# A change to a kernel

A Trainium2 kernel in raw Bass. Each change is traced through the code before it is run; then its result is given, and at the end why.

## The inputs

From the reference program:

~~~python
D_MODEL = 2048
BATCH = 1
SEQ = 512
DEPTH = 1
DEC_BATCH = 8
DEC_SEQ = 1
PAST_LEN = 512
PAGE_SIZE = 128
ATTN_HEADS = 8
ATTN_HEAD_DIM = 128
IDX_HEADS = 16
IDX_HEAD_DIM = 64
TOPK_MAX = 256
Q_BLOCK = 128
RET_HEADS = 8
RET_DK = 128
RET_DV = 128
RET_CHUNK = 128
ROPE_BASE = 10000.0
D_FF = 4 * D_MODEL
EPS = 1e-6
MIX_WIDTH = ATTN_HEADS * ATTN_HEAD_DIM + RET_HEADS * RET_DV
PROJ_SPLITS = (ATTN_HEADS * ATTN_HEAD_DIM, ATTN_HEAD_DIM, ATTN_HEAD_DIM,
               IDX_HEADS * IDX_HEAD_DIM, IDX_HEAD_DIM, IDX_HEADS,
               RET_HEADS * RET_DK, RET_HEADS * RET_DK, RET_HEADS * RET_DV, RET_HEADS * RET_DV)
PROJ_WIDTH = sum(PROJ_SPLITS)
kernel_name = 'dsa_retention_parallel_hybrid_step'
_drawn_inputs = setup_inputs
def setup_inputs(seed: int = 0) -> dict:
    key = jax.random.key(seed)
    ks = jax.random.split(key, 17)
    n_pages = PAST_LEN // PAGE_SIZE
    used = DEC_BATCH * n_pages
    n_pool = used + max(1, used // 4)
    f32 = jnp.float32
    gamma = 1.0 - jnp.exp2(-5.0 - jnp.arange(RET_HEADS, dtype=f32))
    ret_std = jnp.sqrt(1.0 / (1.0 - gamma ** 2)) * (RET_DK ** -0.5)
    page_table = jax.random.permutation(ks[6], n_pool)[:used].reshape(DEC_BATCH, n_pages).astype(jnp.int32)
    return {
        'x_prompt': jax.random.normal(ks[0], (BATCH, SEQ, D_MODEL), f32),
        'x_sample': jax.random.normal(ks[1], (DEC_BATCH, DEC_SEQ, D_MODEL), f32),
        'cache_k': jax.random.normal(ks[2], (n_pool, PAGE_SIZE, ATTN_HEAD_DIM), f32),
        'cache_v': jax.random.normal(ks[3], (n_pool, PAGE_SIZE, ATTN_HEAD_DIM), f32),
        'cache_idx_k': jax.random.normal(ks[4], (n_pool, PAGE_SIZE, IDX_HEAD_DIM), f32),
        'state_ret': jax.random.normal(ks[5], (DEC_BATCH, RET_HEADS, RET_DK, RET_DV), f32) * ret_std[None, :, None, None],
        'page_table': page_table,
        'norm1_g': 1.0 + 0.02 * jax.random.normal(ks[7], (D_MODEL,), f32),
        'w_in': jax.random.normal(ks[8], (D_MODEL, PROJ_WIDTH), f32) * (D_MODEL ** -0.5),
        'idx_k_norm_g': 1.0 + 0.02 * jax.random.normal(ks[9], (IDX_HEAD_DIM,), f32),
        'idx_k_norm_b': 0.02 * jax.random.normal(ks[10], (IDX_HEAD_DIM,), f32),
        'w_out': jax.random.normal(ks[11], (MIX_WIDTH, D_MODEL), f32) * (MIX_WIDTH ** -0.5),
        'norm2_g': 1.0 + 0.02 * jax.random.normal(ks[12], (D_MODEL,), f32),
        'w_up': jax.random.normal(ks[13], (D_MODEL, D_FF), f32) * (D_MODEL ** -0.5),
        'w_down': jax.random.normal(ks[14], (D_FF, D_MODEL), f32) * (D_FF ** -0.5),
        'final_norm_g': 1.0 + 0.02 * jax.random.normal(ks[15], (D_MODEL,), f32),
    }
def setup_inputs(seed=0):
    import zlib
    import numpy as np
    out = dict(_drawn_inputs(seed))
    spreads = {}
    factors = {'norm2_g': 3.364, 'final_norm_g': 2.733}
    for name, (base, spread) in spreads.items():
        noise = np.random.default_rng([zlib.crc32(name.encode()), seed]).standard_normal(out[name].shape)
        drawn = base * np.exp(spread * noise) if base else spread * noise
        out[name] = __import__('jax').numpy.asarray(drawn.astype(out[name].dtype))
    for name, factor in factors.items():
        out[name] = (out[name] * factor).astype(out[name].dtype)
    return out
~~~

## The kernel

This version passes the check below. Parts that the changes do not touch are left out, as marked.

~~~python
from contextlib import ExitStack, contextmanager
import concourse.bass as bass
from concourse import mybir
P = 128
D = 2048
KT = D // P
NP_, NS = 512, 8
T = NP_ + NS
HT = T // 2
QB = NP_ // P
NH = 8
IH, ID = 16, 64
# ... lines 13 to 48 left out
class Chain:
# ... lines 50 to 62 left out
    def loop(self, count, per):
        at, n = self.at, self.n
        with self.eng.Fori(0, count) as i:
            self.at, self.n = at + i * per, n
            yield i
            assert self.n - n == per, f"{self.n - n} steps in a round, not {per}"
        self.at, self.n = at, n + count * per
def build(nc, x_prompt, x_sample, cache_k, cache_v, cache_idx_k, state_ret, page_table, norm1_g, w_in,
# ... lines 71 to 73 left out
    with ctx:
# ... lines 75 to 79 left out
        a_hi = at("a_hi", 0, [P, KT, T], F32R)
        a_lo = at("a_lo", 33280, [P, KT, T], F32R)
# ... lines 82 to 85 left out
        mix = at("mix", M0, [P, KT, T])
# ... lines 87 to 92 left out
        qa = at("qa", R0 + 16640, [P, NH, T])
# ... lines 94 to 104 left out
        rq = at("rq", R0, [P, T])
        rk = at("rk", R0 + 2080, [P, T])
        rv = at("rv", R0 + 4160, [P, T])
# ... lines 108 to 115 left out
        for name, shape, dt, nbytes in (
                ("rb", [P, T], F32, 2080), ("ones", [P, P], F32, 512), ("gcol", [P, 48], F32, 192),
                ("st", [P, 88], F32, 352), ("const", [P, 376], F32, 1504), ("kt", [P, T], F32, 2080),
# ... lines 119 to 124 left out
        rb, ones, gcol, st, const, kt, vtok, vs, kit, wi, am, pt_i = small.values()
# ... lines 126 to 193 left out
        zeta, gamma = const[:, 256:288].rearrange("p (k h) -> p k h", h=NH), const[:, 288:296]
# ... lines 195 to 214 left out
        def done(n):
# ... lines 216 to 284 left out
        (s_t1h, s_t1p, s_t1, s_xb, s_n2, s_n2m, s_n2v, s_n2s, s_nf, s_nfm, s_nfv, s_nfs, s_yt,
         s_yx, s_ye, s_out, s_rn, s_chain) = (
# ... lines 287 to 306 left out
        def _(sp):
# ... lines 308 to 352 left out
            with sp.Fori(0, NH) as i:
# ... lines 354 to 394 left out
            sp.wait_ge(s_rst, 16 * NH + 16)
            sp.wait_ge(s_rso, 16 * NH + 16)
            sp.wait_ge(s_head, NH + 1)
# ... lines 398 to 407 left out
            def load_hidden(c, s):
                if c == 0:
# ... lines 410 to 412 left out
                    else:
                        sp.wait_ge(s_used, done(SLOTS * (UP_GROUPS - 1) + (0, 0, 0, 1, 1, 2, 3)[s]))
                elif c == 1:
                    sp.wait_ge(s_used, done(SLOTS * UP_GROUPS - 1))
                    if s in (4, 5):
                        sp.wait_ge(s_hid, 32 * UP_GROUPS)
                    elif s == 6:
                        sp.wait_ge(s_hcl, UP_GROUPS)
                else:
                    last = UP_GROUPS + DOWN_GROUPS * (c - 1) - 1
                    sp.wait_ge(s_used, done(SLOTS * last + s))
# ... lines 424 to 431 left out
            for g in range(GROUPS):
# ... lines 433 to 437 left out
                elif UP_GROUPS < g < GROUPS - 1:
# ... lines 439 to 461 left out
                    c, gg = divmod(g - UP_GROUPS, DOWN_GROUPS)
                    if c + 1 < CHUNKS:
                        for s in (((0, 1), (2, 3), (4, 5), (6,)) if c else ((), (0, 1, 2), (3, 4), (5, 6)))[gg]:
                            load_hidden(c + 1, s)
            for n, (s, count, tb, half) in enumerate(PIECES):
                sp.wait_ge(s_fin[s], count)
                cols = slice(half * D // 2, (half + 1) * D // 2)
                sp.dma_start(y_p[0, tb * P:(tb + 1) * P, cols], out_t[:, tb, cols]).then_inc(s_out, 16)
            sp.wait_ge(s_fin[1], ACT_PIECES + 1)
            sp.dma_start(y_s.rearrange("b o d -> (b o) d"), out_s[:, :]).then_inc(s_out, 16)
            sp.wait_ge(s_out, 16 * (2 * QB + 1))
        @block.gpsimd
        def _(pool):
            def low(n, four_i=0, cols=P):
                slot, raw = n % RING, n % 2
                pool.wait_ge(s_hi, four_i + n + 1)
                pool.wait_ge(s_raw[raw], 8 * four_i + 16 * (n // 2 + 1))
                for part in (slice(0, 4), slice(4, 8)):
                    last = nc.gpsimd.tensor_tensor(w_lo[:, slot, part, 0:cols], w_raw[:, raw, part, 0:cols],
                                                   w_hi[:, slot, part, 0:cols].bitcast(F32), ALU.subtract)
                last.then_inc(s_lo, 1)
            def low_units(first, last):
                with pool.Fori(0, (last - first) // RING) as i:
                    for u in range(RING):
                        low(first + u, 4 * i)
# ... lines 487 to 493 stand in the diff
            for n in range(unit_of(TILE_OUT) + 4, UNITS):
                low(n)
            def low_slot(g, s, which):
                b, count = blk_of(g, which)
                n = SLOTS * g + s
                pool.wait_ge(s_hi, done(n))
                pool.wait_ge(s_blk[b], count)
                if s == S_W7:
                    pool.wait_ge(s_sum, summed(g, S_W7))
                for part in (slice(0, 4), slice(4, 8)):
                    last = nc.gpsimd.tensor_tensor(w_lo[:, ring(n), part, :], raw[:, b, part, :],
                                                   w_hi[:, ring(n), part, :].bitcast(F32), ALU.subtract)
                last.then_inc(s_lo, 1)
            low_slot(0, 0, "22")
            low_slot(0, 2, "11")
            for g in range(GROUPS):
                low_slot(g, 3, "12")
                low_slot(g, 6, "21")
                if g + 1 < GROUPS:
                    low_slot(g + 1, 0, "22")
                    low_slot(g + 1, 2, "11")
        @block.tensor
        def _(pe):
            def unit(n, slot, hi, lo, out, first, last, k0=0, cols=P, ready=None):
                pe.wait_ge(s_lo, n + 1)
                for k in range(8):
                    if ready:
                        ready(k0 + k)
                    for half in range(2):
                        for part, (w, a) in enumerate(((w_hi, hi), (w_hi, lo), (w_lo, hi))):
                            last_mm = nc.tensor.matmul(
                                out[:, half, :], w[:, slot, k, 0:cols], a[:, k0 + k, half * HT:(half + 1) * HT],
                                start=(first and k == 0 and part == 0), stop=(last and k == 7 and part == 2))
                return last_mm
            def tile(m, m_static, n, base_unit, cols=P, ready=None, between=None):
                out = pair(m_static % 2)[0:cols]
                if m_static >= 2:
                    pe.wait_ge(s_evac, m - 1)
                a = unit(n, base_unit % RING, a_hi, a_lo, out, True, False, 0, cols, ready)
                a.then_inc(s_used, 1)
                if between:
                    between()
                b = unit(n + 1, (base_unit + 1) % RING, a_hi, a_lo, out, False, True, 8, cols, ready)
                b.then_inc(s_used, 1)
# ... lines 538 to 547 stand in the diff
                return nc.tensor.transpose(out, x, ident[0:n, 0:n])
            def mm(out, lhsT, rhs, start=True, stop=True):
                return nc.tensor.matmul(out, lhsT, rhs, start=start, stop=stop, skip_group_check=True)
            pe.wait_ge(s_cst, 16)
            pe.wait_ge(s_xs, 16)
            for f in range(KT):
                last = turn(G[:, 0, f * NS:(f + 1) * NS], xs_in[:, f * P:(f + 1) * P], NS)
            last.then_inc(s_xt, 1)
            pe.wait_ge(s_gr, 48)
            turn(G[:, 1, 0:48], graw[:, :], 48).then_inc(s_gt, 1)
            def turn_x(half, tb):
                pe.wait_ge(s_xh[half][tb], 16)
                for q in range(2 * half, 2 * half + 2):
                    e = 8 * half + 2 * tb + q % 2
                    if e >= 4:
                        pe.wait_ge(s_xr, e - 2)
                    for r in range(4):
                        last = turn(B[:, e % 4, r * P:(r + 1) * P], x_in[:, tb, (4 * q + r) * P:(4 * q + r + 1) * P], P)
                    last.then_inc(s_xt, 1)
            for tb in range(QB):
                turn_x(0, tb)
            turn_x(1, 0)
            turn_x(1, 1)
            def x_split_and_turns(k):
                if k in (1, 2):
# ... lines 573 to 600 left out
            qi_tile(0, between=lambda: turn_tokens(kt, P, 0, 2))
            qi_tile(1, between=turn_kiwi)
# ... lines 603 to 607 left out
            qi_tile(7, between=turn_index_keys)
# ... lines 609 to 674 left out
            tile(TILE_VA, TILE_VA, unit_of(TILE_VA), unit_of(TILE_VA), between=turn_sample_probs)
            pe.wait_ge(s_xd, TAKEN0)
            pe.wait_ge(s_pv, 16 * NS * PAGES)
            for b in range(NS):
                for g in range(PAGES):
                    mm(B[:, 0, NH * b:NH * b + NH], vpages[:, PAGES * b + g, :], pt_s[:, g, NH * b:NH * b + NH],
# ... lines 681 to 684 left out
            with pe.Fori(0, NH) as i:
                m0, n0 = TILE_HEAD + 4 * i, unit_of(TILE_HEAD) + 8 * i
                e0 = 24 * i
                def head_tile(u, between=None):
                    tile(m0 + u, TILE_HEAD + u, n0 + 2 * u, unit_of(TILE_HEAD) + 2 * u, between=between)
# ... lines 690 to 692 left out
                def values_and_scores():
# ... lines 694 to 696 left out
                    for k in range(QB):
                        last = turn(B[:, x, k * P:(k + 1) * P], rv[:, k * P:(k + 1) * P], P)
                    last.then_inc(s_xp, 1)
                    turn(B[0:NS, fill(1), 0:P], rv[:, NP_:T], P).then_inc(s_xp, 1)
# ... lines 701 to 704 left out
                def output_and_decay():
# ... lines 706 to 713 left out
                    for k in range(QB):
                        last = mm(B[:, x, k * P:(k + 1) * P], rk[:, k * P:(k + 1) * P], rq[:, k * P:(k + 1) * P])
                    last.then_inc(s_xp, 1)
                    x = fill(12)
                    for k in range(QB):
                        last = turn(B[:, x, k * P:(k + 1) * P], rk[:, k * P:(k + 1) * P], P)
                    last.then_inc(s_xp, 1)
                    turn(B[0:NS, fill(13), 0:P], rk[:, NP_:T], P).then_inc(s_xp, 1)
                head_tile(0)
                head_tile(1, between=values_and_scores)
# ... lines 724 to 731 left out
                head_tile(3, between=output_and_decay)
# ... lines 733 to 746 left out
                for b in range(NS):
                    last = mm(B[:, x, b:b + 1], rs[:, b, :], rq[:, NP_ + b:NP_ + b + 1])
                last.then_inc(s_xp, 1)
                for n, cols in enumerate((slice(0, NP_), slice(NP_, T))):
                    pe.wait_ge(s_sq, 2 * i + 1 + n)
                    mm(B[:, fill(22 + n), 0:cols.stop - cols.start], ones[:, :], rv[:, cols]).then_inc(s_xp, 1)
            for n, (t, half) in enumerate(((0, 0), (1, 0), (0, 1), (1, 1))):
# ... lines 754 to 756 left out
                unit(n, n % RING, a_hi, a_lo, pair((TILE_OUT + t) % 2), half == 0, half == 1, 8 * half,
# ... lines 758 to 761 left out
            for n, (t, half) in enumerate(((14, 0), (15, 0), (14, 1), (15, 1))):
# ... lines 763 to 765 left out
                unit(n, n % RING, a_hi, a_lo, pair((TILE_OUT + t) % 2), half == 0, half == 1, 8 * half
# ... lines 767 to 811 left out
            def up(g):
                a, x = 3, 4
                split = (pair_split, pair_split, block_split(1, 4), block_split(2, 5), block_split(3, 6), None, None)
                for s in range(SLOTS):
# ... lines 816 to 818 left out
                    elif s == 2 and g:
                        pe.wait_ge(s_td, taken_dve(g - 1, "A3"))
                    elif s == 3:
                        pe.wait_ge(s_ta, taken_act(g, "Y"))
                    elif s == 4:
                        pe.wait_ge(s_ta, taken_act(g, "A1"))
                    elif s == 6:
                        pe.wait_ge(s_ta, taken_act(g, "A2"))
                    if g == 0:
                        if s == 5:
                            pe.wait_ge(s_bld, 7)
                        elif s == 6:
# ... lines 831 to 853 left out
            def down(g):
                c, gg = divmod(g - UP_GROUPS, DOWN_GROUPS)
                for s in range(SLOTS):
# ... lines 857 to 861 left out
                    elif s == 1 and g == UP_GROUPS:
                        pe.wait_ge(s_td, taken_dve(g - 1, "A3"))
                    elif s == 2:
                        pe.wait_ge(s_td, taken_dve(g - 1, "A3"))
                    elif s == 3:
                        pe.wait_ge(s_td, taken_dve(g, "Y"))
                    elif s == 4:
                        pe.wait_ge(s_td, taken_dve(g, "A1"))
                    elif s == 6:
# ... lines 871 to 897 left out
            for n, x in enumerate((sqe[:, 1, :], sqe[:, 0, :], ssum[:, :])):
                if n == 0:
                    pe.wait_ge(s_nf, 1)
                elif n == 1:
# ... lines 902 to 911 left out
        def _(act):
# ... lines 913 to 922 left out
            def token_squares(nth, tb, half):
# ... lines 924 to 928 left out
                act_fn(B[0:n, 2:4, :].rearrange("p a b -> p (a b)") if nth > 5 else
                       G[0:n, 2:4, :].rearrange("p a b -> p (a b)"), x, ACT.Square,
                       accum_out=st[0:n, 5 * half + tb:5 * half + tb + 1]).then_inc(s_ssq, 1)
# ... lines 932 to 938 left out
            for f in range(KT):
# ... lines 940 to 944 left out
                act_fn(a_hi[:, f, :], xr[:, f, :], ACT.Identity, scale=g1[:, f:f + 1]).then_inc(s_a0h, 1)
# ... lines 946 to 949 left out
            act_fn(st[:, 10:15], st[:, 5:10], ACT.Sqrt).then_inc(s_sqrt, 1)
# ... lines 951 to 962 left out
            act_fn(st[:, 10:15], st[:, 5:10], ACT.Sqrt).then_inc(s_lns, 1)
# ... lines 964 to 991 left out
            act_fn(p_s[:, :], p_s[:, :], ACT.Exp, bias=st[0:64, 42:43], accum_out=st[0:64, 43:44]).then_inc(s_exps, 1)
# ... lines 993 to 997 left out
            def mixed(first, last):
                for k in range(first, last):
                    nc.scalar.copy(a_hi[:, k, :], mix[:, k, :]).then_inc(s_t1h, 1)
            def act_head(i, last=False):
                base, i8 = unit_of(TILE_HEAD) + 4, 8 * i
                def swap(m, p):
                    act.wait_ge(s_used, 2 * m + 2)
                    for low, high_ in ((0, 64), (64, 0)):
                        ins = nc.scalar.copy(halves(t2[low:low + 64, :]), G[high_:high_ + 64, 2 * p:2 * p + 2, 0:HT])
                    ins.then_inc(s_swap, 1)
                high(base, i8)
                high(base + 1, i8)
                for b in range(QB):
                    act.wait_ge(s_nm, 4 * i + b + 1)
                    n = slice(QOFF[b], QOFF[b] + P * (b + 1))
                    act_fn(p_h[:, n], p_h[:, n], ACT.Exp, bias=st[:, 25 + b:26 + b],
                           accum_out=st[:, 29 + b:30 + b]).then_inc(s_exp, 1)
                high(base + 2, i8)
                high(base + 3, i8)
                swap(TILE_HEAD + 1 + 4 * i, (TILE_HEAD + 1) % 2)
                high(base + 4, i8)
                high(base + 5, i8)
                act.wait_ge(s_rq, i + 1)
                swap(TILE_HEAD + 2 + 4 * i, TILE_HEAD % 2)
                high(base + 6, i8)
                high(base + 7, i8)
# ... lines 1024 to 1044 stand in the diff
            def h2_scaled(j, u):
                act.wait_ge(s_evac, TILE_OUT + 2 * j + u + 1)
                if u == 0 and j:
                    act.wait_ge(s_tl4, j)
                ins = act_fn(hx[:, u, :], xr[:, 2 * j + u, :], ACT.Identity, scale=g2[:, 2 * j + u:2 * j + u + 1])
                if u:
                    ins.then_inc(s_hx, 1)
# ... lines 1052 to 1059 stand in the diff
                if j < 7:
                    act.wait_ge(s_n2, 2 * j + 3)
                else:
                    act.wait_ge(s_sqx, 2)
                for u in range(2):
                    x = xr[:, 2 * j + u, :]
                    ins = act_fn(x, x, ACT.Identity, scale=g2[:, 2 * j + u:2 * j + u + 1])
                ins.then_inc(s_h2, 1)
            def high_slot(g, s, which=None):
                n = SLOTS * g + s
                act.wait_ge(s_used, done(n - RING))
                if which:
                    b, count = blk_of(g, which)
                    act.wait_ge(s_blk[b], count)
                    if s == S_W7:
                        act.wait_ge(s_sum, summed(g, S_W7))
                    x = raw[:, b, :, :]
                else:
                    act.wait_ge(s_sum, summed(g, s))
                    x = weight_sum(g).rearrange("p (k c) -> p k c", c=P)
                nc.scalar.copy(w_hi[:, ring(n), :, :], x).then_inc(s_hi, 1)
            for j in range(8):
                if j < 7:
                    for u in range(4):
                        high(unit_of(TILE_OUT) + 4 + 4 * j + u)
# ... lines 1085 to 1114 left out
            act.wait_ge(s_used, done(1))
# ... lines 1116 to 1165 left out
            def next_slots(g):
                start_sum(g + 1)
                high_slot(g + 1, 0, "22")
                if is_up(g):
                    act.wait_ge(s_used, done(SLOTS * g + 4))
# ... lines 1171 to 1173 left out
                if g == 0:
                    act.wait_ge(s_n2v, 1)
                    act_fn(st[:, 75:80], st[:, 70:75], ACT.Sqrt).then_inc(s_n2s, 1)
# ... lines 1177 to 1194 left out
            def window(g):
# ... lines 1196 to 1202 left out
                elif prev_up:
# ... lines 1204 to 1206 left out
                elif g:
                    high_slot(g, 4)
                if is_up(g) and g:
                    if g == 1:
                        act.wait_ge(s_rel, 1)
                    act.wait_ge(s_used, done(SLOTS * g + 1))
                    act_fn(hb[:, 2:4, :], Z[:, 4:6, 0:HT], ACT.Identity, scale=-1.0).then_inc(s_ta, 1)
                if g == 1:
                    hidden_squared(0)
                    act.wait_ge(s_used, done(SLOTS * g + 2))
                    nc.scalar.copy(hb[:, 0, :], Z[:, 3, 0:HT]).then_inc(s_ta, 1)
                if g == 0:
                    high_slot(g, 4)
                    block_high(x22_hi[:, :, :], blocks[:, 1, :, HT:T])
                    act.wait_ge(s_used, done(SLOTS * g + 2))
# ... lines 1222 to 1229 left out
                if is_up(g) and g > 1:
                    act.wait_ge(s_used, done(SLOTS * g + 2))
# ... lines 1232 to 1240 left out
                    squared(0)
                    squared(1)
            for g in range(TAIL_GROUP + 1):
                window(g)
            for g in range(TAIL_GROUP + 1, GROUPS):
                tail_window(g)
            rows_of(KT - 4)
            rows_of(KT - 3)
            act.wait_ge(s_lo, lo_pool(GROUPS - 1, S_W7))
            act.wait_ge(s_sum, summed(GROUPS - 1, S_W3))
            act.wait_ge(s_end, 1)
            act_fn(sqe[:, 0, :], xr[:, KT - 2, :], ACT.Square).then_inc(s_sqf, 1)
            rows_of(KT - 2)
            act.wait_ge(s_nfv, 1)
            act_fn(st[:, 75:80], st[:, 70:75], ACT.Sqrt).then_inc(s_nfs, 1)
            rows_of(KT - 1)
            act.wait_ge(s_rn, 1)
            act.wait_ge(s_ye, KT)
            for s, _, tb, half in PIECES:
                if s == 1:
                    x = out_t[:, tb, half * D // 2:(half + 1) * D // 2]
                    act_fn(x, x, ACT.Identity, scale=st[:, 75 + tb:76 + tb]).then_inc(s_fin[1], 1)
            act_fn(out_s[:, :], out_s[:, :], ACT.Identity, scale=st[0:NS, 79:80]).then_inc(s_fin[1], 1)
        @block.vector
# ... lines 1265 to 1272 stand in the diff
                ins = v.tensor_tensor(y, y, t, ALU.mult)
                if done:
                    ins.then_inc(done, 1)
                else:
                    step(ins)
            step(v.memset(ones[:, :], 1.0))
            v.memset(st[:, :], 1.0).then_inc(s_set, 1)
            dve.wait_ge(s_xt, 1)
            v.tensor_copy(xr[:, :, NP_:T], G[:, 0, 0:KT * NS].rearrange("p (f n) -> p f n", n=NS)).then_inc(s_xr, 1)
            dve.wait_ge(s_gt, 1)
            v.tensor_copy(gcol[:, :], G[:, 1, 0:48]).then_inc(s_gc, 1)
            def x_turned(e):
                half, tb, q = e // 8, e % 8 // 2, e // 8 * 2 + e % 2
                dve.wait_ge(s_xt, e + 2)
                v.tensor_copy(xr[:, 4 * q:4 * q + 4, tb * P:(tb + 1) * P],
                              B[:, e % 4, :].rearrange("p (f n) -> p f n", n=P)).then_inc(s_xr, 1)
            for e in range(8):
                x_turned(e)
            dve.wait_ge(s_gc, 1)
            for f in range(KT):
                for e in {1: (8, 9, 10, 11), 2: (12, 13), 3: (14, 15)}.get(f, ()):
                    x_turned(e)
                dve.wait_ge(s_a0h, f + 1)
                v.scalar_tensor_tensor(out=a_lo[:, f, :], in0=xr[:, f, :], scalar=g1[:, f:f + 1],
                                       in1=a_hi[:, f, :].bitcast(F32), op0=ALU.mult, op1=ALU.subtract).then_inc(s_a0, 1)
            dve.wait_ge(s_ssq, 10)
            step(v.tensor_tensor(st[:, 5:10], st[:, 0:5], st[:, 5:10], ALU.add))
            v.tensor_scalar(st[:, 5:10], st[:, 5:10], 1.0 / D, EPS, ALU.mult, ALU.add).then_inc(s_var, 1)
            dve.wait_ge(s_sqrt, 1)
            newton(st[:, 10:15], st[:, 5:10], st[:, 15:20])
            dve.wait_ge(s_cst, 16)
            for tb in range(5):
                last = v.tensor_scalar(rdiag[:, tb, :], ident, st[:, 10 + tb:11 + tb], None, ALU.mult)
# ... lines 1306 to 1330 left out
            ki, mu, var, y5, t5 = ki5[:, :, 0:ID], st[:, 20:25], st[:, 5:10], st[:, 10:15], st[:, 15:20]
# ... lines 1332 to 1341 left out
            step(v.tensor_tensor(xc[:, :, :], ki, spread(mu), ALU.subtract))
            step(v.tensor_tensor(sq5[:, :, :], xc[:, :, :], xc[:, :, :], ALU.mult))
            step(v.tensor_reduce(var, sq5[:, :, :], X, ALU.add))
            step(v.tensor_scalar(var, var, 1.0 / ID, EPS, ALU.mult, ALU.add))
            last = v.tensor_copy(t5, var)
            last.then_inc(s_lnv, 1)
            dve.wait_ge(s_lns, 1)
            newton(y5, var, t5)
# ... lines 1350 to 1420 left out
            with step.loop(4, 4 * 4 * 2) as i:
                def take(*blocks):
                    done = {}
                    for r in range(TOPK // 8 // 4):
                        for find in (True, False):
                            for n, scores in enumerate(blocks):
                                m8 = st[0:scores.shape[0], 48 + 8 * n:56 + 8 * n]
                                if n in done:
                                    step.wait(done[n])
                                    v.tensor_copy(st[:, 65 + n:66 + n], st[:, 64:65])
                                done[n] = step.mark(v.max(m8, scores) if find else
                                                    v.match_replace(scores, m8, scores, TAKEN))
                    step.wait(done[1])
                    v.tensor_copy(st[:, 66:67], st[:, 64:65])
# ... lines 1435 to 1439 left out
            v.tensor_copy(qam[:, :].rearrange("p (b x) -> p b x", x=72)[:, :, 0:NH],
# ... lines 1441 to 1452 left out
            v.tensor_reduce(st[0:64, 42:43], p_s[:, :], X, ALU.max, negate=True).then_inc(s_nms, 1)
            dve.wait_ge(s_exps, 1)
            step(v.reciprocal(st[0:64, 44:45], st[0:64, 43:44]))
            v.tensor_scalar(p_s[:, :], p_s[:, :], st[0:64, 44:45], None, ALU.mult).then_inc(s_ps, 1)
            dve.wait_ge(s_ps, 1)
            v.tensor_scalar(diag_s[:, :], ident[0:64, 0:64], p_s[:, CL:CL + 1], None, ALU.mult).then_inc(s_dg, 1)
            dve.wait_ge(s_apt, 1)
            v.tensor_copy(pt_s[:, :, :], B[:, 0, 0:256].rearrange("p (k n) -> p k n", n=64)).then_inc(s_xd, 1)
            dve.wait_ge(s_apt, 2)
            v.tensor_copy(pown_s[:, :], B[0:NS, 1, 0:64]).then_inc(s_xd, 1)
            scaled(halves(vt[:, :]), TILE_VA, TILE_VA % 2)
            dve.wait_ge(s_y, 5)
            v.tensor_copy(vtok[:, :, :], B[:, 2, :].rearrange("p (k d) -> p k d", d=P)).then_inc(s_yd, 1)
            dve.wait_ge(s_y, 6)
            v.tensor_copy(vs[:, :], B[0:NS, 3, 0:P]).then_inc(s_yd, 1)
            dve.wait_ge(s_so, 1)
            o_pages, o_own = (B[:, b, 0:64].rearrange("p (b h) -> p h b", h=NH) for b in range(2))
            step(v.tensor_copy(mix[:, 0:NH, NP_:T], o_pages))
            v.tensor_tensor(mix[:, 0:NH, NP_:T], o_own, mix[:, 0:NH, NP_:T], ALU.add).then_inc(s_head, 1)
            def split_thirds(out, x, parts):
                hi = out[0:NS, :]
                step(v.tensor_copy(hi, x))
                for r, part in list(zip(THIRDS, parts))[1:]:
                    dst = out[r:r + NS, :]
                    last = v.tensor_copy(dst, x) if part == "hi" else v.tensor_tensor(dst, x, hi.bitcast(F32), ALU.subtract)
# ... lines 1478 to 1484 stand in the diff
                    return e % 4
                def rotate(out, m, p, s_out, nth, c):
                    dve.wait_ge(s_used, 2 * m + 2)
                    dve.wait_ge(s_swap, 2 * i + nth)
                    v.scalar_tensor_tensor(out=halves(out), in0=pair(p), scalar=c, in1=halves(cs[:, 0, :]),
                                           op0=ALU.mult, op1=ALU.mult)
                    v.scalar_tensor_tensor(out=t2[:, :], in0=t2[:, :], scalar=c, in1=cs[:, 1, :],
                                           op0=ALU.mult, op1=ALU.mult).then_inc(s_evac, 1)
                    dve.wait_ge(s_evac, m + 1)
                    v.tensor_tensor(out, out, t2[:, :], ALU.add).then_inc(s_out, 1)
                v.tensor_copy(st[:, 37:41], zeta[:, :, one(i)].rearrange("p k o -> p (k o)"))
                step(v.tensor_copy(st[:, 41:42], gamma[:, one(i)]))
                v.tensor_copy(qc[:, :], row(qa, i)[:, 0:NP_]).then_inc(s_qc, 1)
                scaled(halves(rv[:, :]), m0, TILE_HEAD % 2)
                v.tensor_copy(vtok_r[:, :, :], B[:, full(0), :].rearrange("p (k d) -> p k d", d=P)).then_inc(s_xd, 1)
                split_thirds(vs_tok, B[0:NS, full(1), 0:P], ("hi", "lo", "hi")).then_inc(s_xd, 1)
                for b in range(QB):
                    n = slice(QOFF[b], QOFF[b] + P * (b + 1))
                    x = full(2 + b)
                    v.scalar_tensor_tensor(out=p_h[:, n], in0=B[:, x, 0:P * (b + 1)], scalar=scale,
                                           in1=cmask if b == 0 else am[:, b - 1, 0:P * (b + 1)],
                                           op0=ALU.mult, op1=ALU.add).then_inc(s_xd, 1)
                    dve.wait_ge(s_xd, e0 + TAKEN0 + b + 3)
                    v.tensor_reduce(st[:, 25 + b:26 + b], p_h[:, n], X, ALU.max, negate=True).then_inc(s_nm, 1)
                for b in range(QB):
                    n = slice(QOFF[b], QOFF[b] + P * (b + 1))
                    dve.wait_ge(s_exp, 4 * i + b + 1)
                    step(v.reciprocal(st[:, 33 + b:34 + b], st[:, 29 + b:30 + b]))
                    last = v.tensor_scalar(p_h[:, n], p_h[:, n], st[:, 33 + b:34 + b], None, ALU.mult)
                last.then_inc(s_pn, 1)
                rotate(rq[:, :], m0 + 1, (TILE_HEAD + 1) % 2, s_rq, 1, 1.0)
# ... lines 1516 to 1518 left out
                rotate(rk[:, :], m0 + 2, TILE_HEAD % 2, s_rk, 2, P ** -0.5)
                v.tensor_copy(row(mix, i)[:, 0:NP_], B[:, full(10), :]).then_inc(s_xd, 1)
                dve.wait_ge(s_dh, 32 * i + 32)
                v.tensor_tensor(sd_h[:, :].rearrange("p (k n) -> p k n", n=P),
                                B[:, full(11), :].rearrange("p (k n) -> p k n", n=P),
                                dh[:, :].unsqueeze(1).to_broadcast([P, QB, P]), ALU.mult).then_inc(s_xd, 1)
                dve.wait_ge(s_rst, 16 * i + 16)
                v.tensor_scalar(ktok[:, :, :], B[:, full(12), :].rearrange("p (k d) -> p k d", d=P),
                                st[:, 40:41], None, ALU.mult).then_inc(s_xd, 1)
                split_thirds(ks_tok, B[0:NS, full(13), 0:P], ("hi", "hi", "lo")).then_inc(s_xd, 1)
                v.tensor_tensor(qd[:, :, :], rq[:, P:NP_].rearrange("p (k n) -> p k n", n=P),
                                gq[:, :].unsqueeze(1).to_broadcast([P, QB - 1, P]), ALU.mult)
                v.tensor_tensor(vbd[:, :, :], vs_tok[:, :].bitcast(F32).unsqueeze(1).to_broadcast([K3, NS, P]),
                                ident3.unsqueeze(2).to_broadcast([K3, NS, P]), ALU.mult).then_inc(s_vbd, 1)
                scaled(halves(rg[:, :]), m0 + 3, (TILE_HEAD + 1) % 2)
                v.tensor_copy(rc[:, 0, :], B[:, full(14), 0:P]).then_inc(s_xd, 1)
                for k in range(1, QB):
                    x = full(14 + k)
                    dve.wait_ge(s_xd, e0 + TAKEN0 + 14 + k)
                    v.scalar_tensor_tensor(out=rc[:, k, :] if k < QB - 1 else rst[:, :], in0=rc[:, k - 1, :],
                                           scalar=gq[:, P - 1:P], in1=B[:, x, 0:P], op0=ALU.mult, op1=ALU.add
                                           ).then_inc(s_xd, 1)
                dve.wait_ge(s_rs, 16 * i + 16)
                for j in range(2):
                    r4 = rs[:, 4 * j:4 * j + 4, :]
                    v.scalar_tensor_tensor(out=r4, in0=r4, scalar=st[:, 41:42],
# ... lines 1545 to 1550 stand in the diff
                                    ALU.mult, ALU.add).then_inc(s_xd, 1)
# ... lines 1552 to 1566 stand in the diff
                (b22, n22), (b21, n21) = (blk_of(g, x) for x in ("22", "21"))
                dve.wait_ge(s_blk[b21], n21)
                if g:
                    dve.wait_ge(s_s22, g)
                    x = weight_sum(g)
                    v.tensor_tensor(x, x, flat(raw[:, b21, :, :]), ALU.add).then_inc(s_sum, 1)
                else:
                    dve.wait_ge(s_blk[b22], n22)
                    v.tensor_tensor(weight_sum(g), flat(raw[:, b21, :, :]), flat(raw[:, b22, :, :]), ALU.add
                                    ).then_inc(s_sum, 1)
            def sum7(g):
                (b21, n21), (b11, n11) = (blk_of(g, x) for x in ("21", "11"))
                dve.wait_ge(s_sum, summed(g, S_W5))
                dve.wait_ge(s_blk[b11], n11)
                v.tensor_tensor(flat(raw[:, b21, :, :]), flat(raw[:, b21, :, :]), flat(raw[:, b11, :, :]), ALU.add
                                ).then_inc(s_sum, 1)
            def add_block(g, s, which):
                b, count = blk_of(g, which)
                dve.wait_ge(s_blk[b], count)
                dve.wait_ge(s_ld, lo_dve(g, S_W5 if s == S_W6 else S_W6))
                x = weight_sum(g)
                v.tensor_tensor(x, x, flat(raw[:, b, :, :]), ALU.add).then_inc(s_sum, 1)
            def low_sum(g, s):
                n = SLOTS * g + s
                dve.wait_ge(s_sum, summed(g, s))
                dve.wait_ge(s_hi, done(n))
                v.tensor_tensor(flat(w_lo[:, ring(n), :, :]), weight_sum(g), flat(w_hi[:, ring(n), :, :].bitcast(F32)),
                                ALU.subtract).then_inc(s_ld, 1)
            def add_out(t):
                if t < 2:
                    n = unit_of(TILE_OUT) + 3 + t
                elif t < 14:
# ... lines 1599 to 1610 left out
            def sums_of_pair(j):
# ... lines 1612 to 1614 left out
                step(v.tensor_tensor(tt[:, 1, :], hx[:, 0, 0:HT], hx[:, 0, HT:T], ALU.subtract))
                step(v.tensor_tensor(tt[:, 0, :], tt[:, 1, :], hx[:, 1, HT:T], ALU.add))
                v.tensor_tensor(tt[:, 0, :], tt[:, 0, :], hx[:, 1, 0:HT], ALU.subtract).then_inc(s_ths, 1)
                dve.wait_ge(s_th4, j + 1)
                v.tensor_tensor(m_lo[:, :, j, :], tt[:, :, :], m_hi[:, :, j, :].bitcast(F32), ALU.subtract
                                ).then_inc(s_tl4, 1)
            def t3_of_pair(j):
                dve.wait_ge(s_h2, j + 1)
                v.tensor_tensor(xr[:, 2 * j, HT:T], xr[:, 2 * j + 1, HT:T], xr[:, 2 * j, HT:T], ALU.subtract
# ... lines 1624 to 1635 left out
            def t2_of_pairs(first, last):
                dve.wait_ge(s_t3, last)
                dve.wait_ge(s_used, SLOT0 - 2)
                v.scalar_tensor_tensor(out=t2_sum[:, first:last, :], in0=blocks[:, 0, first:last, 0:HT], scalar=-1.0,
                                       in1=blocks[:, 0, first:last, HT:T], op0=ALU.mult, op1=ALU.subtract
                                       ).then_inc(s_t2s, 1)
            def block_low(out, x, hi, n):
                dve.wait_ge(s_bh, n)
                v.tensor_tensor(out, x, hi.bitcast(F32), ALU.subtract).then_inc(s_bld, 1)
# ... lines 1645 to 1666 left out
            def take_a3(g):
                dve.wait_ge(s_used, done(SLOTS * g + 6))
                if is_up(g):
                    dve.wait_ge(s_ta, taken_act(g, "Y"))
                    x = hb[:, 2:4, :]
                    v.tensor_tensor(x, x, Z[:, 3, 0:HT].unsqueeze(1).to_broadcast([P, 2, HT]), ALU.subtract
# ... lines 1673 to 1677 left out
                v.tensor_tensor(x, x, Z[:, 0:2, 0:HT].unsqueeze(2).to_broadcast([P, 2, 2, HT]), ALU.subtract
                                ).then_inc(s_td, 1)
            def take_xy(g):
                dve.wait_ge(s_used, done(SLOTS * g + 5))
# ... lines 1682 to 1690 left out
            def take_y(g):
                gg = (g - UP_GROUPS) % DOWN_GROUPS
                dve.wait_ge(s_used, done(SLOTS * g + 1))
# ... lines 1694 to 1696 left out
                else:
                    ins = v.tensor_tensor(x, x, Z[:, 2:6, 0:HT], ALU.subtract)
# ... lines 1699 to 1704 left out
            def take_a(g, nth):
                gg = (g - UP_GROUPS) % DOWN_GROUPS
                dve.wait_ge(s_used, done(SLOTS * g + (2, 4)[nth]))
# ... lines 1708 to 1717 left out
            def hidden_sums(g):
                h = squares_of(g).rearrange("p (c n) -> p c n", c=5)
                dve.wait_ge(s_sqh, 2 * g + 2)
                v.tensor_tensor(ht[:, 0, :], h[:, 3, :], hb[:, 4, :], ALU.subtract)
                step(v.tensor_tensor(h[:, 1, :], h[:, 0, :], hb[:, 4, :], ALU.subtract))
                step(v.scalar_tensor_tensor(out=ht[:, 1, :], in0=h[:, 0, :], scalar=-1.0, in1=ht[:, 0, :],
                                            op0=ALU.mult, op1=ALU.subtract))
                v.scalar_tensor_tensor(out=h[:, 4, :], in0=ht[:, 1, :], scalar=-1.0, in1=h[:, 2, :],
                                       op0=ALU.mult, op1=ALU.subtract).then_inc(s_comb, 1)
            def hidden_low(g):
                dve.wait_ge(s_hch, 2 * g + 1)
                v.tensor_tensor(hc_lo[:, 5:7, :], ht[:, :, :], hc_hi[:, 5:7, :].bitcast(F32), ALU.subtract)
                dve.wait_ge(s_hch, 2 * g + 2)
                v.tensor_tensor(hc_lo[:, 0:5, :].rearrange("p c n -> p (c n)"), squares_of(g),
                                hc_hi[:, 0:5, :].rearrange("p c n -> p (c n)").bitcast(F32), ALU.subtract
# ... lines 1733 to 1745 left out
            def window(g):
# ... lines 1747 to 1780 left out
                if g == 0:
                    dve.wait_ge(s_n2m, 1)
                    v.tensor_scalar(st[:, 70:74], Z[:, 0, 0:4], 1.0 / D, EPS, ALU.mult, ALU.add)
                    v.tensor_scalar(st[0:NS, 74:75], Z[0:NS, 0, 4:5], 1.0 / D, EPS, ALU.mult, ALU.add
# ... lines 1785 to 1789 left out
                if g == 0:
                    dve.wait_ge(s_n2s, 1)
                    newton(st[:, 75:80], st[:, 70:75], st[:, 80:85])
                    for tb in range(5):
                        last = v.tensor_scalar(ndiag[:, tb, :], ident, st[:, 75 + tb:76 + tb], None, ALU.mult)
# ... lines 1795 to 1826 left out
            for q, f in enumerate((KT - 2, KT - 1)):
                x = xr[:, f, :].rearrange("p (h n) -> p h n", h=2)
                if q:
                    dve.wait_ge(s_used, done(SLOTS * GROUPS - 1))
                v.tensor_tensor(x, x, Z[:, q, 0:HT].unsqueeze(1).to_broadcast([P, 2, HT]), ALU.subtract
                                ).then_inc(s_end, 1)
            dve.wait_ge(s_end, 2)
            dve.wait_ge(s_lo, lo_pool(GROUPS - 1, S_W7))
            v.tensor_tensor(sqe[:, 1, :], xr[:, KT - 1, :], xr[:, KT - 1, :], ALU.mult).then_inc(s_nf, 1)
            finished(KT - 2)
            add_final_square(KT - 4)
            dve.wait_ge(s_sqf, KT - 2)
            dve.wait_ge(s_ssq2, KT - 3)
            v.tensor_tensor(ssum[:, :], ssum[:, :], sqb[:, 1, :], ALU.add).then_inc(s_nf, 1)
            finished(KT - 1)
            dve.wait_ge(s_nfm, 1)
            parts = ((st[:, 70:74], slice(0, P), 0, 4), (st[0:NS, 74:75], slice(0, NS), 4, 5))
            for n in range(3):
                for var, rows_, c0, c1 in parts:
                    x = Z[rows_, 2, 8 * n + c0:8 * n + c1]
                    if n == 0:
                        ins = v.tensor_scalar(var, x, 1.0 / D, EPS, ALU.mult, ALU.add)
                    else:
                        ins = v.scalar_tensor_tensor(out=var, in0=x, scalar=1.0 / D, in1=var,
                                                     op0=ALU.mult, op1=ALU.add)
                if n < 2:
# ... lines 1853 to 1859 stand in the diff
                if s == 0:
                    x = out_t[:, tb, half * D // 2:(half + 1) * D // 2]
                    v.tensor_scalar(x, x, st[:, 75 + tb:76 + tb], None, ALU.mult).then_inc(s_fin[0], 1)
_INS = ['x_prompt', 'x_sample', 'cache_k', 'cache_v', 'cache_idx_k', 'state_ret', 'page_table', 'norm1_g', 'w_in',
        'idx_k_norm_g', 'idx_k_norm_b', 'w_out', 'norm2_g', 'w_up', 'w_down', 'final_norm_g']
_OUTS = [(1, 512, 2048), (8, 1, 2048), (1, 512, 128), (1, 512, 128), (1, 512, 64), (1, 8, 128, 128),
         (8, 1, 128), (8, 1, 128), (8, 1, 64), (8, 8, 128, 128)]
def shape_constants():
    import numpy as np
    lg = np.log1p(-np.exp2(-5.0 - np.arange(NH, dtype=np.float64)))
    p = np.arange(P)
    const = np.zeros((P, 376), np.float32)
    const[:, 0:P] = np.eye(P)
    const[:, P:2 * P] = np.where(p[None, :] <= p[:, None], 0.0, MASKED)
    const[:, 256:288] = np.exp((NP_ - 1.0 - (p[:, None, None] + P * np.arange(QB)[None, :, None]))
                               * lg[None, None, :]).reshape(P, 32)
    const[:, 288:296] = np.exp(lg)[None, :]
    const[0:NS, 296:360] = np.repeat(np.eye(NS), 8, axis=1)
    const[0:64, 360:368] = np.repeat(np.eye(NS), 8, axis=0)
    for r in THIRDS:
        const[r:r + NS, 368:376] = np.eye(NS)
    diff = np.arange(NP_)[None, :] - p[:, None]
    decay = np.where(diff[None] >= 0, np.exp(np.maximum(diff, 0)[None] * lg[:, None, None]), 0.0).astype(np.float32)
    inv = (np.float32(10000.0) ** (-np.arange(64, dtype=np.float32) / np.float32(64))).astype(np.float32)
    pos = np.concatenate([np.arange(NP_), np.full(NS, CL)]).astype(np.float32)
# ... lines 1885 to 1906 left out
~~~

## The check

Each version is built for the chip and then run in the instruction-level simulator with its race detector on. The run must end, and the outputs must be finite and agree with the reference within bounds. A version can fail by a data race, a semaphore race, a deadlock, NaN or inf, wrong values, a read of memory that it has not written, or a refusal by the build. The simulator fills memory that was never written with NaN and refuses most reads of bytes that still belong to an earlier tile.

## Change 1, to the kernel above

~~~diff
--- before.py
+++ after.py
@@ -487,7 +487,7 @@
             for n in range(6):
                 low(n, cols=KIWI if n in (2, 3) else P)
             low_units(6, unit_of(TILE_OUT) + 4)
-            for k in range(NH):
+            for k in range(2, NH):
                 pool.wait_ge(s_t1h, k + 1)
                 nc.gpsimd.tensor_tensor(a_lo[:, k, :], mix[:, k, :], a_hi[:, k, :].bitcast(F32), ALU.subtract
                                         ).then_inc(s_t1p, 1)
@@ -538,10 +538,12 @@
             def x_split(k):
                 pe.wait_ge(s_a0, k + 1)
             def mixed_split(k):
-                if k < NH:
-                    pe.wait_ge(s_t1p, k + 1)
+                if k < 2:
+                    pe.wait_ge(s_t1, k + 1)
+                elif k < NH:
+                    pe.wait_ge(s_t1p, k - 1)
                 else:
-                    pe.wait_ge(s_t1, k + 1 - NH)
+                    pe.wait_ge(s_t1, k + 3 - NH)
             def h2_split(k):
                 pe.wait_ge(s_t2, k + 1)
             def turn(out, x, n):
@@ -1024,21 +1026,23 @@
                 act.wait_ge(s_evac, TILE_HEAD + 4 * i + 4)
                 act_fn(t2[:, :], rg[:, :], ACT.Tanh, scale=0.5).then_inc(s_th, 1)
                 if last:
-                    mixed(0, 4)
+                    mixed(0, 5)
                 act.wait_ge(s_xd, 24 * i + TAKEN0 + 21)
                 act_fn(rv[:, 0:NP_], ro[:, 0:NP_], ACT.Square).then_inc(s_sq, 1)
+                if last:
+                    mixed(5, 6)
                 act.wait_ge(s_xd, 24 * i + TAKEN0 + 22)
                 act_fn(rv[:, NP_:T], ro[:, NP_:T], ACT.Square).then_inc(s_sq, 1)
                 act.dma_start(rs_p[0, one(i), :, :].rearrange("a d e -> (a d) e"), rst[:, :]).then_inc(s_rst, 16)
                 act.dma_start(rs_s[:, one(i), :, :].rearrange("b a d e -> d (b a) e"), rs[:, :, :]).then_inc(s_rso, 16)
                 if last:
-                    mixed(4, 5)
+                    mixed(6, 10)
                 act.wait_ge(s_xd, 24 * i + TAKEN0 + 24)
                 act_fn(rk[:, :], rv[:, :], ACT.Sqrt).then_inc(s_hs, 1)
             with act.Fori(0, NH - 1) as i:
                 act_head(i)
             act_head(NH - 1, last=True)
-            mixed(5, KT - 1)
+            mixed(10, KT - 1)
             act.wait_ge(s_head, NH + 1)
             mixed(KT - 1, KT)
             act.dma_start(xr[:, :, :], xt_dram).then_inc(s_xb, 16)
@@ -1052,8 +1056,8 @@
             def pair_high(j):
                 act.wait_ge(s_ths, j + 1)
                 if j == 0:
-                    act.wait_ge(s_t1p, NH)
-                    act.wait_ge(s_t1, NH)
+                    act.wait_ge(s_t1p, NH - 2)
+                    act.wait_ge(s_t1, NH + 2)
                 nc.scalar.copy(m_hi[:, :, j, :], tt[:, :, :]).then_inc(s_th4, 1)
             def h2_kept(j):
                 act.wait_ge(s_kept[j % 2], 16 * (j // 2 + 1))
@@ -1265,8 +1269,10 @@
         def _(dve):
             v = nc.vector
             step = Chain(dve, s_chain)
-            def newton(y, var, t, done=None):
+            def newton(y, var, t, between=None, done=None):
                 step(v.reciprocal(y, y))
+                if between:
+                    between()
                 step(v.tensor_tensor(t, var, y, ALU.mult))
                 step(v.tensor_tensor(t, t, y, ALU.mult))
                 step(v.tensor_scalar(t, t, -0.5, 1.5, ALU.mult, ALU.add))
@@ -1478,7 +1484,11 @@
                 return last
             v.memset(ks_tok[:, :].bitcast(F32), 0.0)
             step(v.memset(vs_tok[:, :].bitcast(F32), 0.0))
-            with step.loop(NH, 14) as i:
+            def mixed_low(k):
+                dve.wait_ge(s_t1h, k + 1)
+                v.tensor_tensor(a_lo[:, k, :], mix[:, k, :], a_hi[:, k, :].bitcast(F32), ALU.subtract
+                                ).then_inc(s_t1, 1)
+            def dve_head(i, last=False):
                 m0, e0 = TILE_HEAD + 4 * i, 24 * i
                 def full(e):
                     dve.wait_ge(s_xp, e0 + e + 1)
@@ -1545,6 +1555,9 @@
                                            in1=B[:, full(18 + j), :].rearrange("p (b e) -> p b e", e=P),
                                            op0=ALU.mult, op1=ALU.add).then_inc(s_xd, 1)
                 v.tensor_copy(ro[:, 0:NP_], B[:, full(20), :]).then_inc(s_xd, 1)
+                if last:
+                    mixed_low(0)
+                    mixed_low(1)
                 v.tensor_copy(ro[:, NP_:T], B[:, full(21), 0:NS]).then_inc(s_xd, 1)
                 for n, cols in enumerate((slice(0, NP_), slice(NP_, T))):
                     v.tensor_scalar(rv[:, cols], B[:, full(22 + n), 0:cols.stop - cols.start], 1.0 / P, EPS,
@@ -1552,15 +1565,18 @@
                 dve.wait_ge(s_th, i + 1)
                 step(v.scalar_tensor_tensor(out=rg[:, :], in0=t2[:, :], scalar=1.0, in1=rg[:, :],
                                             op0=ALU.add, op1=ALU.mult))
+                if last:
+                    mixed_low(8)
+                    mixed_low(9)
                 dve.wait_ge(s_hs, i + 1)
-                newton(rk[:, :], rv[:, :], rq[:, :])
+                newton(rk[:, :], rv[:, :], rq[:, :], lambda: [mixed_low(k) for k in range(10, KT - 1)] if last else None)
                 step(v.tensor_tensor(rk[:, :], rk[:, :], ro[:, :], ALU.mult))
                 v.scalar_tensor_tensor(out=row(mix, i + NH), in0=rk[:, :], scalar=0.5, in1=rg[:, :],
                                        op0=ALU.mult, op1=ALU.mult).then_inc(s_head, 1)
-            for k in range(NH, KT):
-                dve.wait_ge(s_t1h, k + 1)
-                v.tensor_tensor(a_lo[:, k, :], mix[:, k, :], a_hi[:, k, :].bitcast(F32), ALU.subtract
-                                ).then_inc(s_t1, 1)
+            with step.loop(NH - 1, 14) as i:
+                dve_head(i)
+            dve_head(NH - 1, last=True)
+            mixed_low(KT - 1)
             v.memset(ssum[:, :], 0.0).then_inc(s_n2, 1)
             dve.wait_ge(s_xb, 16)
             def sum5(g):
@@ -1853,7 +1869,7 @@
                     step(ins)
             ins.then_inc(s_nfv, 1)
             dve.wait_ge(s_nfs, 1)
-            newton(st[:, 75:80], st[:, 70:75], st[:, 80:85], s_rn)
+            newton(st[:, 75:80], st[:, 70:75], st[:, 80:85], done=s_rn)
             dve.wait_ge(s_rn, 1)
             dve.wait_ge(s_ye, KT)
             for s, _, tb, half in PIECES:
~~~

### Trace

1. The hunks, in order.
 - GpSimd: `for k in range(2, NH)` forms `a_lo[:, k, :]` for rows 2..7 only, with six increments of `s_t1p`.
 - TensorE `mixed_split`: rows 0 and 1 wait `s_t1 >= k+1`, rows 2..7 wait `s_t1p >= k-1`, rows 8..15 wait `s_t1 >= k+3-NH`.
 - ScalarE `act_head`, last head: `mixed(0, 5)`, `mixed(5, 6)`, `mixed(6, 10)`, then `mixed(10, KT - 1)` after it. These write `a_hi` and raise `s_t1h`.
 - ScalarE `pair_high`: waits become `s_t1p >= 6` and `s_t1 >= 10`.
 - VectorE `newton`: new fourth parameter `between`, with `done` fifth.
 - VectorE: new `mixed_low`; the head loop body becomes `dve_head(i, last=False)`.
 - VectorE in `dve_head`: `mixed_low(0)` and `(1)` between the two `ro` copies, `(8)` and `(9)` before the `s_hs` wait, 10..14 inside `newton`; afterwards a loop of seven heads, the last head, and `mixed_low(KT - 1)`.
 - VectorE tail: `done=s_rn` by keyword.

2. Do the counts of the two low-part semaphores fit the intended order? GpSimd makes row 2 raise `s_t1p` to 1 and row 7 raise it to 6; `pe.wait_ge(s_t1p, k - 1)` asks 1 for k=2 and 6 for k=7. VectorE's intended order is 0, 1, 8, 9, 10..14, 15, so `s_t1` runs 1, 2, 3, 4, 5..9, 10. The wait `k + 3 - NH` asks 3 for k=8, 9 for k=14 and 10 for k=15. `pair_high` asks 6 and 10, the two totals. The arithmetic is consistent as long as each `mixed_low` is issued once.

3. ScalarE in the last head, i=7. Is `a_hi` overwritten while TensorE still reads it? `act.wait_ge(s_evac, TILE_HEAD + 4 * i + 4)` precedes the tanh and `mixed(0, 5)`. That count arrives when VectorE has evacuated tile m0+3, the last head tile that reads `a_hi` and `a_lo`, so the overwrite follows the reads.

4. Are the `mix` rows written before the earlier copies? Row 7 has its prompt part written by `v.tensor_copy(row(mix, i)[:, 0:NP_], B[:, full(10), :])` in head 7; it is copied in `mixed(6, 10)`, after the wait for `s_xd` at `24 * i + TAKEN0 + 22`. Rows 8 and 9 are outputs of heads 0 and 1, whose instructions lie several heads back on VectorE, a strict FIFO engine by the Trainium skill's PSUM page. Row 15 still waits for `s_head >= NH + 1`. Nothing is read early here.

5. Would the intended last head block? Event 20 on VectorE raises `s_xd` to the +21 level before `mixed_low(0)`, and ScalarE issues `mixed(0, 5)` before it waits for +21, so the `s_t1h` counts 1 and 2 come. At `mixed_low(8)` all 24 events of the head are taken, so ScalarE passes +22 and reaches `mixed(6, 10)`. Rows 10..14 come after ScalarE's `s_hs`, and `mixed(10, KT - 1)` needs nothing later from VectorE. With `last=True` the order resolves.

6. Now the first loop trip, `dve_head(i)` under `with step.loop(NH - 1, 14)`. The parameter is `last=False`. Does it stay False down to the new tests? In the body of the same function, for the softmax normalisation, stand:
 `last = v.tensor_scalar(p_h[:, n], p_h[:, n], st[:, 33 + b:34 + b], None, ALU.mult)`
 `last.then_inc(s_pn, 1)`.
 These lines sit at the function's own level, the assignment inside a `for b` loop, which opens no scope in Python. Formerly they stood in a `with` block, where the name meant nothing else. Now they rebind the parameter `last` to an instruction object.

7. Does another scope shield it? `split_thirds` and `rotate` are separate functions, and an assignment to `last` in `split_thirds` is local to it. The assignment in step 6 belongs to `dve_head` itself. Every later `if last:` and the lambda `... if last else None`, which reads the closure's current value, see the instruction object. It is an object with a `then_inc` method; no printed line gives it a false truth value, and an ordinary Python object is true.

8. So the loop body, traced once for i = 0..6, contains `mixed_low(0)`, `(1)`, `(8)`, `(9)` and 10..14 as well. Trip i=0 on VectorE: after the first `ro` copy, which raises `s_xd` to `TAKEN0 + 21`, comes `dve.wait_ge(s_t1h, 1)`.

9. Who can raise `s_t1h`? The printed increments are in `mixed`, on ScalarE, called under `if last:` in `act_head` or after it. Is ScalarE's own flag shadowed too? The printed lines of `act_head` bind `ins`, `n`, `base` and `i8`, never `last`; its loop call `act_head(i)` therefore emits no `mixed`. With `s_t1h` at 0, VectorE stands.

10. The cycle follows with numbers. ScalarE in trip 0 passes `TAKEN0 + 21`, squares the prompt columns, then runs `act.wait_ge(s_xd, 24 * i + TAKEN0 + 22)`. That increment belongs to `v.tensor_copy(ro[:, NP_:T], ...)`, queued behind VectorE's wait. ScalarE cannot leave head 0, so it never reaches `act_head(NH - 1, last=True)` and its first `mixed(0, 5)`. Each engine waits on the other on every schedule. TensorE likewise waits for the second `s_sq`, and so starves.

11. Remaining places. `newton` calls shown with three arguments keep their meaning, and the former positional `s_rn` is now `done=s_rn`. `mixed_low` calls no `step`, so the assertion of 14 per round does not fire from the additions. The repeated `s_t1` increments and `a_lo` overwrites in trips 0..6 would be wrong too, but the first wait stops the run before any of them executes.

12. Weighing. The counts and the intended last head hold. The rebinding of `last` makes the seven loop heads carry the last head's waits, and VectorE stops in head 0 on `s_t1h >= 1` while ScalarE waits for the increment behind it. It is certain on every schedule and comes before the corrupted counts. A deadlock is the forecast.

Verdict before the run: it deadlocks (chance of passing: 3 in 100).

### Result

The version deadlocked.

~~~text
DeadlockException: Deadlock detected!
simulate(): machine quiescent with 8 timeline(s) still parked — deadlock:
  Core 0: ACT waits for DVE, DVE waits for ACT.
  The program has branches, so an instruction said to be still to come may never run.
  Core 0: ACT is stuck at I-19121 (Activation, kernel.py:921): head_bank_taken (Sem172) is 23 and must be >= 24. DVE I-22383 (TensorCopy, kernel.py:1509) adds 1 on each pass of its loop, and DVE is stuck in that loop at I-22571; 47 more instructions would add to it.
  Core 0: DVE is stuck at I-22571 (TensorTensor, kernel.py:1489): mixed_hi (Sem185) is 0 and must be >= 1. ACT I-19175 (TensorCopy, kernel.py:1002) would add 1, but comes 36 instructions after I-19121, where ACT is stuck; 15 more instructions would add to it.
  Core 0: SP is stuck at I-25588 (FusedRegOps, just before kernel.py:359): head_done (Sem184) is 1 and must be >= 2. DVE I-22640 (TensorScalarPtr, kernel.py:1574) would add 1, but comes 33 instructions after I-22571, where DVE is stuck; 1 more instruction would add to it.
  Core 0: PE is stuck at I-5279 (EventSemaphore, just before kernel.py:552): ret_squared (Sem181) is 1 and must be >= 2. ACT I-19117 (Activation, kernel.py:921) adds 1 on each pass of its loop, and ACT is stuck in that loop at I-19121; 3 more instructions would add to it.
  Core 0: PL is stuck at I-25596 (FusedRegOps, just before kernel.py:480): weights_hi (Sem102) is 50 and must be >= 51. ACT 
~~~

## Trying a fix

Step 6 found it: `last = v.tensor_scalar(...)` rebinds the flag. DVE therefore wants mixed_hi (`s_t1h`) 1 at 0 in the loop, while ACT wants head_bank_taken (`s_xd`) 24 at 23. The repair must keep the flag intact; renaming the parameter also covers any left-out `last`.

~~~diff
--- before.py
+++ after.py
@@ -1489,5 +1489,5 @@
                 v.tensor_tensor(a_lo[:, k, :], mix[:, k, :], a_hi[:, k, :].bitcast(F32), ALU.subtract
                                 ).then_inc(s_t1, 1)
-            def dve_head(i, last=False):
+            def dve_head(i, final_head=False):
                 m0, e0 = TILE_HEAD + 4 * i, 24 * i
                 def full(e):
@@ -1556,5 +1556,5 @@
                                            op0=ALU.mult, op1=ALU.add).then_inc(s_xd, 1)
                 v.tensor_copy(ro[:, 0:NP_], B[:, full(20), :]).then_inc(s_xd, 1)
-                if last:
+                if final_head:
                     mixed_low(0)
                     mixed_low(1)
@@ -1566,9 +1566,10 @@
                 step(v.scalar_tensor_tensor(out=rg[:, :], in0=t2[:, :], scalar=1.0, in1=rg[:, :],
                                             op0=ALU.add, op1=ALU.mult))
-                if last:
+                if final_head:
                     mixed_low(8)
                     mixed_low(9)
                 dve.wait_ge(s_hs, i + 1)
-                newton(rk[:, :], rv[:, :], rq[:, :], lambda: [mixed_low(k) for k in range(10, KT - 1)] if last else None)
+                newton(rk[:, :], rv[:, :], rq[:, :],
+                       lambda: [mixed_low(k) for k in range(10, KT - 1)] if final_head else None)
                 step(v.tensor_tensor(rk[:, :], rk[:, :], ro[:, :], ALU.mult))
                 v.scalar_tensor_tensor(out=row(mix, i + NH), in0=rk[:, :], scalar=0.5, in1=rg[:, :],
@@ -1576,5 +1577,5 @@
             with step.loop(NH - 1, 14) as i:
                 dve_head(i)
-            dve_head(NH - 1, last=True)
+            dve_head(NH - 1, final_head=True)
             mixed_low(KT - 1)
             v.memset(ssum[:, :], 0.0).then_inc(s_n2, 1)
~~~

With `final_head` never reassigned, the seven-trip loop emits no `mixed_low`, and `s_t1` receives ten increments in the order 0, 1, 8 to 14, 15, as its waits expect. The last head's `s_t1h` waits resolve by step 5. The remaining risks are left-out helpers that receive an integer head index, and a race in the moved copies that the deadlock hid. The printed ordering speaks against such a race, so a pass is likely. Chance of passing: 86 in 100.

The patched version passed the check.

The run confirms that keeping the flag intact removes the deadlock, and that the counts and the last head's order hold; the patched version was not run on a chip. It cures the fault, adds no wait and gives up no part of the change. Lines 1516 to 1518 of `dve_head` are left out, so whether they bind `last` cannot be seen; with the new name such a binding could not change the flag. `act_head(i, last=False)` shows no rebinding in its printed lines and needs no mending.

## Why change 1 failed

Python's rule decides the case: a parameter is a local name of its function, and a `for` loop opens no scope, so an assignment in the loop replaces the flag for all later tests. Before the change the body stood under `step.loop(NH, 14)` and no printed line of it tested `last`, so the assignment did no harm. Two in-order queues then each wait for an increment behind the other's wait. A chip would hang as well, since the Trainium skill's page on debugging hangs lists unsatisfiable semaphore waits as a cause.

The trace in hindsight. The forecast was right. Step 6 decided it, by following `last` from the signature to the softmax loop; steps 8 to 10 gave the stuck pair. The numbers of the message recount with `TAKEN0` equal to 2. Step 9 relied on printed lines for who raises `s_t1h`; the message supports it, naming ACT's copy and 15 more, sixteen in all, one for each row. The repeated `s_t1` increments and `a_lo` overwrites of step 11 were not run; the patched version lacks them. Step 3 leans on `scaled`, whose body is left out; the passing run is consistent with it.

To carry over. When a loop body is turned into a function with a flag parameter, search the whole body for assignments to that name before trusting any later test of it, since a rebinding can emit the special case's waits in every trip.
